# A change to a kernel

A Trainium2 kernel in Tile for eight cores. Each change is traced through the code before it is run; then its result is given, and at the end why.

## The inputs

From the reference program:

~~~python
D_MODEL = 1024
BATCH = 1
SEQ = 512
DEPTH = 2
D_MIX = D_MODEL
GROUP = D_MIX // 4
HEAD_DIM = 64
N_HEADS = GROUP // HEAD_DIM
D_IN = 10 * GROUP
CONV_WIDTH = 31
RET_CHUNK = 128
RET_ROT_THETA = 10000.0
MOBA_BLOCK = 256
MOBA_TOPK = 3
MOBA_QCHUNK = 64
ROPE_THETA = 500000.0
ROT_DIM = HEAD_DIM // 4
POOL_WINDOWS = (2, 4, 8, 16)
POOL_GROUP = GROUP // len(POOL_WINDOWS)
D_FF = -(-8 * D_MODEL // (3 * 256)) * 256
NEG = -1e30
kernel_name = "hybrid_parallel_conv_ret_moba_pool"
_drawn_inputs = setup_float32
def setup_float32(seed: int = 0) -> dict:
    key = jax.random.key(0)
    ks = jax.random.split(key, 24)
    f32 = jnp.float32
    nrm = lambda k, shp, sc: jax.random.normal(k, shp, f32) * sc
    L = DEPTH
    return {
        "x": nrm(ks[0], (BATCH, SEQ, D_MODEL), 1.0),
        "attn_pre_g": 1.0 + nrm(ks[1], (L, D_MODEL), 0.05),
        "w_in": nrm(ks[2], (L, D_MODEL, D_IN), D_MODEL ** -0.5),
        "conv_w": nrm(ks[3], (L, CONV_WIDTH, GROUP), CONV_WIDTH ** -0.5),
        "conv_b": nrm(ks[4], (L, GROUP), 0.02),
        "conv_ln_g": 1.0 + nrm(ks[5], (L, GROUP), 0.05),
        "conv_ln_b": nrm(ks[6], (L, GROUP), 0.02),
        "ret_gn_g": 1.0 + nrm(ks[7], (L, GROUP), 0.05),
        "ret_gn_b": nrm(ks[8], (L, GROUP), 0.02),
        "pool_w": nrm(ks[9], (L, len(POOL_WINDOWS), POOL_GROUP, POOL_GROUP), POOL_GROUP ** -0.5),
        "pool_b": nrm(ks[10], (L, GROUP), 0.02),
        "pool_scale": 1.0 + nrm(ks[11], (L, GROUP), 0.1),
        "w_out": nrm(ks[12], (L, D_MIX, D_MODEL), D_MIX ** -0.5),
        "attn_post_g": 1.0 + nrm(ks[13], (L, D_MODEL), 0.05),
        "ffn_pre_g": 1.0 + nrm(ks[14], (L, D_MODEL), 0.05),
        "w_gate": nrm(ks[15], (L, D_MODEL, D_FF), D_MODEL ** -0.5),
        "w_up": nrm(ks[16], (L, D_MODEL, D_FF), D_MODEL ** -0.5),
        "w_down": nrm(ks[17], (L, D_FF, D_MODEL), D_FF ** -0.5),
        "ffn_post_g": 1.0 + nrm(ks[18], (L, D_MODEL), 0.05),
    }
def setup_float32(seed=0):
    import zlib
    import numpy as np
    out = dict(_drawn_inputs(seed))
    spreads = {}
    factors = {'conv_ln_b': 4.734, 'ret_gn_b': 5.349, 'pool_b': 2.938}
    for name, (base, spread) in spreads.items():
        noise = np.random.default_rng([zlib.crc32(name.encode()), seed]).standard_normal(out[name].shape)
        drawn = base * np.exp(spread * noise) if base else spread * noise
        out[name] = __import__('jax').numpy.asarray(drawn.astype(out[name].dtype))
    for name, factor in factors.items():
        out[name] = (out[name] * factor).astype(out[name].dtype)
    return out
def setup_inputs():
    return {k: jnp.asarray(v).astype(jnp.bfloat16) for k, v in setup_float32(0).items()}
~~~

## The kernel

This version passes the check below. Parts that the changes do not touch are left out, as marked.

~~~python
import ml_dtypes
import numpy as np
import concourse.bass as bass
from concourse import mybir
BF = mybir.dt.bfloat16
F32 = mybir.dt.float32
ACT = mybir.ActivationFunctionType
ALU = mybir.AluOpType
GROUPS = [list(range(8))]
AX = ("core_a", "core_b", "hbm")
HX = ("core_b", "hbm")
D = 1024
S = 512
T = 64
L = 2
FF = 352
MT = (128, 128, 96)
HP = (1, 2, 2, 3)
SPLIT = ((0, 5), (5, 8))
PIECES = (3, 2, 2, 1)
P0 = 32
LN_EXP = "natural_log_exp_and_others"
SILU = "silu_and_others"
OFF = {}
# ... lines 25 to 29 left out
NB = _o
CB1 = OFF["dec"][0]
NF = 6
# ... lines 33 to 46 left out
def _tables():
# ... lines 48 to 51 left out
    for c in range(8):
        ret = c < 4
        h = c % 4
        def put(name, val):
            o, w = OFF[name]
            tb[c, : val.shape[0], o : o + val.shape[1]] = val
# ... lines 58 to 64 left out
        R = np.zeros((64, 64))
# ... lines 66 to 103 left out
def _static():
    t = np.zeros((128, 192), np.float32)
    t[:, 0:128] = np.eye(128)
    sel = np.zeros((31, 4, 8))
    for r in range(4):
        for j in range(8):
            i = 30 - 4 * j - r
            if i >= 0:
                sel[i, r, j] = 0.5
    t[0:31, 128:160] = sel.reshape(31, 32)
    t[:, 160:192] = np.tile(np.eye(32), (4, 1))
    return t.astype(ml_dtypes.bfloat16)
def kernel(tc, ins, outs):
# ... lines 117 to 124 left out
    ET = mybir.EngineType
# ... lines 126 to 133 left out
    ):
        def bank(name, dt=F32, shape=(128, 512)):
            return pp.tile(list(shape), dt, name=name, tag="bank")
        st = wp.tile([128, 192], BF, name="st")
        pid = sy.partition_id()
        xrow = wp.tile([64, D], BF, name="xrow")
        a.dma_start(out=xrow[:], in_=ins["x"][0])
        a.dma_start(out=st[:], in_=ts[:, :])
        vecA = wp.tile([16, 128], BF, name="vecA")
# ... lines 143 to 145 left out
        cf = wp.tile([128, NF], F32, name="cf")
        cb = wp.tile([128, NB], BF, name="cb")
        def C(name, rows=128):
            o, w = OFF[name]
            return cb[0:rows, o : o + w]
        def ccol(i, rows=128):
            return cf[0:rows, i : i + 1]
        vec1 = wp.tile([56, 128], BF, name="vec1")
        vec2 = wp.tile([10, 64], BF, name="vec2")
        v.memset(vec2[:], 0.0)
        wpool = wp.tile([64, L, 64], BF, name="wpool")
        g.dma_start(out=wpool[:], in_=ins["pool_w"].rearrange("l o c d -> (o c) l d"))
        cwr = wp.tile([31, L, 32], BF, name="cwr")
# ... lines 159 to 165 left out
        for l in range(L):
            W_in.append(wp.tile([128, 8, 384], BF, name=f"win{l}"))
            W_c.append(wp.tile([128, 2, D], BF, name=f"wc{l}"))
            W_o.append(wp.tile([128, 8, D], BF, name=f"wo{l}"))
            W_g.append(wp.tile([128, 8, 2 * FF], BF, name=f"wg{l}"))
            W_d.append(wp.tile([128, 3, D], BF, name=f"wd{l}"))
        def load_in(l, segs=(0, 1, 2, 3), conv=True):
            w = W_in[l]
            src = ins["w_in"][l].rearrange("(k p) c -> p k c", p=128)
            for s_ in segs:
                c = (0, 64, 128, 256)[s_]
                sy.dma_start(out=w[:, :, c : c + 64], in_=src[:, :, bass.ds(hbase + 256 * s_, 64)])
            for s_ in range(2 if conv else 0):
                sy.dma_start(out=w[:, :, 320 + 32 * s_ : 352 + 32 * s_], in_=src[:, :, bass.ds(cbase + 256 * s_, 32)])
        def load_out(l):
            src = ins["w_out"][l]
            sy.dma_start(out=W_c[l][:], in_=src[0:256, :].rearrange("(s p) d -> p s d", p=128))
            sy.dma_start(out=W_o[l][0:64, :, :], in_=src[256:768, :].rearrange("(s p) d -> p s d", p=64))
            sy.dma_start(out=W_o[l][64:128, 0:4, :], in_=src[768:1024, :].rearrange("(s p) d -> p s d", p=64))
        def load_gate(l):
            sy.dma_start(out=W_g[l][:, :, 0:FF], in_=ins["w_gate"][l].rearrange("(k p) f -> p k f", p=128))
        def load_ffn(l):
            wu = ins["w_up"][l].rearrange("(k p) f -> p k f", p=128)
            sy.dma_start(out=W_g[l][:, :, FF + 32 : 2 * FF], in_=wu[:, :, 0:320])
            sy.dma_start(out=W_g[l][:, :, FF : FF + 32], in_=wu[:, :, 320:FF])
            sy.dma_start(out=W_d[l][:, 0:2, :], in_=ins["w_down"][l, 0:256, :].rearrange("(m p) d -> p m d", p=128))
            sy.dma_start(out=W_d[l][0:96, 2, :], in_=ins["w_down"][l, 256:352, :])
# ... lines 193 to 198 left out
        ones_rms = wp.tile([128, 128], BF, name="ones_rms")
        v.memset(ones_rms[:], 1.0 / D)
        eps6 = wp.tile([128, 1], F32, name="eps6")
        v.memset(eps6[:], 1e-6)
        eps5 = wp.tile([64, 1], F32, name="eps5")
        v.memset(eps5[:], 1e-5)
        zrow = wp.tile([1, 128], BF, name="zrow")
        v.memset(zrow[:], 0.0)
        wrm = wp.tile([128, 512], BF, name="wrm")
        v.memset(wrm[:], 0.0)
        Ka = wp.tile([128, S], BF, name="Ka")
        v.memset(Ka[64:128, :], 0.0)
        Qa = wp.tile([128, S], BF, name="Qa")
        v.memset(Qa[64:128, :], 0.0)
        VE = wp.tile([128, 4, 128], BF, name="VE")
        v.memset(VE[:, :, 64:128], 1.0)
        H4 = wp.tile([128, P0 + S], BF, name="H4")
        v.memset(H4[:, 0 : P0 + 4], 0.0)
        def warm(n):
            wb = bank("wb")
            for _ in range(n):
                pe.matmul(wb[:], ones_rms[:], wrm[:], start=True, stop=True)
        warm(5)
        ptx = bank("ptx", BF, (128, 8, T))
        for k in range(8):
            pe.transpose(ptx[:, k, :], xrow[:, 128 * k : 128 * k + 128], ident[0:64, 0:64])
        x0 = ap.tile([128, 8, T], F32, name="x0")
        pvA = bank("pvA", BF, (128, 16))
        pe.transpose(pvA[:], vecA[:], ident[0:16, 0:16])
        gcolA = wp.tile([128, L, 8], F32, name="gcolA")
        v.tensor_copy(gcolA[:], pvA[:].rearrange("p (l k) -> p l k", l=L))
        gcol = wp.tile([128, 56], F32, name="gcol")
        vcol = wp.tile([64, 10], F32, name="vcol")
        gnc = wp.tile([64, 4], F32, name="gnc")
        pbs = wp.tile([64, 2], F32, name="pbs")
        cvb = wp.tile([128, 2], F32, name="cvb")
        v.memset(cvb[:], 0.0)
        Wdiag = [wp.tile([128, 8, 32], BF, name=f"wdg{l}") for l in range(L)]
        def setup_conv():
            for l in range(L):
                pw = bank("pw", F32, (128, 8))
                for r in range(4):
                    pe.matmul(pw[32 * r : 32 * r + 32, :], cwr[:, l, :], st[0:31, 128 + 8 * r : 136 + 8 * r],
                              start=True, stop=True)
                wc = tp.tile([128, 8], F32, name=f"wcv{l}")
                a.activation(wc[:], pw[:], ACT.Copy)
                v.tensor_tensor(
                    Wdiag[l][:], st[:, 160:192].unsqueeze(1).to_broadcast([128, 8, 32]),
                    wc[:].unsqueeze(2).to_broadcast([128, 8, 32]), op=ALU.mult)
        def setup_vec():
            pv2 = bank("pv2", BF, (64, 10))
            pe.transpose(pv2[:], vec2[:], ident[0:10, 0:10])
            a.activation(vcol[:], pv2[:], ACT.Copy)
            v.tensor_scalar(gnc[:], vcol[:, 0:4], ccol(3, 64), None, op0=ALU.mult)
            v.tensor_tensor(pbs[:], vcol[:, 4:6], vcol[:, 6:8], op=ALU.mult)
            v.tensor_copy(cvb[0:32, :], vcol[0:32, 8:10])
        def fold_a(l, both=False):
            px = bank("px", BF, (64, 8, 128))
            for k in range(8):
                pe.transpose(px[:, k, :], W_in[l][:, k, 256:320], ident)
            wx = t4.tile([64, 8, 128], BF, name="wx", tag="t4")
            if both:
                v.tensor_copy(wx[:, 0:4, :], px[:, 0:4, :])
                v.tensor_copy(wx[:, 4:8, :], px[:, 4:8, :])
            else:
                a.activation(wx[:], px[:], ACT.Copy)
            return wx
        def fold_b(l, wx):
            pxw = bank("pxw", F32, (128, 8, 64))
            for k in range(8):
                pe.matmul(pxw[:, k, :], wx[:, k, :], wpool[:, l, :], start=True, stop=True)
            return pxw
        def centre(l):
            vs = tp.tile([128, 8], F32, name="vs")
            wv = W_in[l][:, :, 128:192]
            v.reduce_sum(vs[:], wv, axis=mybir.AxisListType.X)
            v.tensor_scalar(vs[:], vs[:], ccol(3), -1.0 / 64, op0=ALU.mult, op1=ALU.mult)
            g.tensor_tensor(wv, wv, vs[:].unsqueeze(2).to_broadcast([128, 8, 64]), op=ALU.add)
        def rstd_of(parts, dt=F32):
            sq = t2p.tile([128, 8, T], BF, name="sq", tag="t2")
            ms = bank("ms", F32, (128, T))
            for src, k0, n in parts:
                a.activation(sq[:, k0 : k0 + n, :], src, ACT.Square)
                for k in range(k0, k0 + n):
                    pe.matmul(ms[:], ones_rms[:], sq[:, k, :], start=(k == 0), stop=(k == 7))
            lg = tp.tile([128, T], F32, name="lg")
            a.activation(lg[:], ms[:], ACT.Ln, bias=eps6[:])
            rs = tp.tile([128, T], dt, name=f"rs{dt}")
            a.activation(rs[:], lg[:], ACT.Exp, scale=-0.5)
            return rs, ms
        def halves(t):
            return [(t[:, lo:hi, :], lo, hi - lo) for lo, hi in SPLIT]
        def gb(which, l, lo=0, n=8):
            ga = gcolA[:, l, :] if which == 0 else gcol[:, 16 * (which - 1) + 8 * l : 16 * (which - 1) + 8 * l + 8]
            return ga[:, lo : lo + n].unsqueeze(2).to_broadcast([128, n, T])
        def send_h(xg, rs, nm):
            hs = [ap.tile([128, w_, 8, T], BF, name=f"h{nm}_{i}") for i, w_ in enumerate(HP)]
            mine = [tp.tile([128, w_, T], BF, name=f"hm{i}") for i, w_ in enumerate(HP)]
            with tc.collective(replica_groups=GROUPS, shared_outs=[h[:] for h in hs], sems=4, stream="ag") as cc:
                k0 = 0
                for i, w_ in enumerate(HP):
                    v.tensor_tensor(mine[i][:], xg[:, k0 : k0 + w_, :],
                                    rs[:].unsqueeze(1).to_broadcast([128, w_, T]), op=ALU.mult)
                    k0 += w_
                    inc = cc.remote_dma_broadcast_einops(hs[i][:], mine[i][:], remote_sem=cc.sems[i],
                                                         repeat="R p k t -> S p k R t")
                    cc.wait_inc(cc.sems[i], inc, acquire=[hs[i][:]])
            hk = []
            for i, w_ in enumerate(HP):
                hk += [hs[i][:, j] for j in range(w_)]
            return hs, hk, mine
        def prep(x, gb1, gb2):
            xa = ap.tile([128, 8, T], BF, name="xa")
            v.scalar_tensor_tensor(xa[:], x, 2.0, gb1, op0=ALU.mult, op1=ALU.mult)
            xb_ = ap.tile([128, 8, T], BF, name="xb_")
            v.tensor_tensor(xb_[:], x, gb2, op=ALU.mult)
            return xa, xb_
        def gsquare(w1, l1):
            gq = wp.tile([128, 8, 128], BF, name=f"gq{w1}{l1}")
            c = 16 * (w1 - 1) + 8 * l1
            a.activation(gq[:], gcol[:, c : c + 8].unsqueeze(2).to_broadcast([128, 8, 128]), ACT.Square,
                         scale=1.0 / 32)
            return gq
        def fuse(parts, xt, Ae, xab, w1, l1, gq, gg, nm, nwarm):
            xa, xb_ = xab
            sq = t2p.tile([128, 8, T], BF, name="sq", tag="t2")
            zx = t2p.tile([128, 8, T], BF, name="zx", tag="t2")
            ms, mx, mc = bank("ms", F32, (128, T)), bank("mx", F32, (128, T)), bank("mc", F32, (128, T))
            zgg = t2p.tile([128, 8, T], BF, name="zgg", tag="t2")
            for src, k0, n in parts:
                a.activation(sq[:, k0 : k0 + n, :], src, ACT.Square)
                v.tensor_tensor(zx[:, k0 : k0 + n, :], src, xa[:, k0 : k0 + n, :], op=ALU.mult)
                for k in range(k0, k0 + n):
                    pe.matmul(ms[:], ones_rms[:], sq[:, k, :], start=(k == 0), stop=(k == 7))
            for src, k0, n in parts:
                for k in range(k0, k0 + n):
                    pe.matmul(mc[:], gq[:, k, :], sq[:, k, :], start=(k == 0), stop=(k == 7))
                for k in range(k0, k0 + n):
                    pe.matmul(mx[:], ones_rms[:], zx[:, k, :], start=(k == 0), stop=(k == 7))
            warm(nwarm)
            def zg2(i):
                src, k0, n = parts[i]
                v.tensor_tensor(zgg[:, k0 : k0 + n, :], src, gg[:, k0 : k0 + n].unsqueeze(2).to_broadcast([128, n, T]),
                                op=ALU.mult)
            def small(n, dt=F32):
                return tp.tile([128, T], dt, name=n)
            lg, s_, r_, lq, q_ = small("lg"), small("s_", BF), small("r_"), small("lq"), small("q_", BF)
            tA, tC, t1, t2, rb = small("tA"), small("tC"), small("t1"), small("t2s"), small("rb", BF)
            ws = t2p.tile([128, 8, T], BF, name="ws", tag="t2")
            w2 = t2p.tile([128, 8, T], BF, name="w2", tag="t2")
            a.activation(lg[:], ms[:], ACT.Ln, bias=eps6[:])
            a.activation(s_[:], lg[:], ACT.Exp, scale=0.5)
            a.activation(r_[:], lg[:], ACT.Exp, scale=-0.5)
            zg2(0)
            v.scalar_tensor_tensor(tA[:], ms[:], 1e-6, Ae[:], op0=ALU.add, op1=ALU.mult)
            v.tensor_tensor(tC[:], tA[:], mc[:], op=ALU.add)
            v.tensor_tensor(t1[:], mx[:], s_[:], op=ALU.mult)
            v.tensor_tensor(t2[:], t1[:], tC[:], op=ALU.add)
            g.tensor_tensor(ws[:], xb_[:], s_[:].unsqueeze(1).to_broadcast([128, 8, T]), op=ALU.mult)
            a.activation(lq[:], t2[:], ACT.Ln)
            a.activation(q_[:], lq[:], ACT.Exp, scale=-0.5)
            zg2(1)
            for lo, hi in ((0, 3), (3, 8)):
                v.tensor_tensor(w2[:, lo:hi, :], ws[:, lo:hi, :], zgg[:, lo:hi, :], op=ALU.add)
            hs, hk, _ = send_h(w2, q_, nm)
            zg = t2p.tile([128, 8, T], BF, name="zg", tag="t2")
            for src, k0, n in parts:
                v.tensor_tensor(zg[:, k0 : k0 + n, :], src, gb(w1, l1, k0, n), op=ALU.mult)
            v.tensor_copy(rb[:], r_[:])
            tt = t2p.tile([128, 8, T], BF, name="tt", tag="t2")
            v.tensor_tensor(tt[:], zg[:], rb[:].unsqueeze(1).to_broadcast([128, 8, T]), op=ALU.mult)
            xn = ap.tile([128, 8, T], F32, name=f"x{nm}{l1}")
            v.tensor_tensor(xn[:], xt[:], tt[:], op=ALU.add)
            r2_, An = small("r2_"), tp.tile([128, T], F32, name=f"Ae{nm}")
            v.tensor_tensor(r2_[:], r_[:], r_[:], op=ALU.mult)
            v.tensor_tensor(An[:], t2[:], r2_[:], op=ALU.mult)
            return hs, hk, xn, An
        def residual(parts, xt, which, l, nm, nwarm, dt=F32):
            zg = t2p.tile([128, 8, T], BF, name="zg", tag="t2")
            rs, _ = rstd_of(parts, BF)
            warm(nwarm)
            for src, k0, n in parts:
                v.tensor_tensor(zg[:, k0 : k0 + n, :], src, gb(which, l, k0, n), op=ALU.mult)
            tt = t2p.tile([128, 8, T], BF, name="tt", tag="t2")
            xn = ap.tile([128, 8, T], dt, name=f"x{nm}{l}")
            for lo, hi in SPLIT:
                v.tensor_tensor(tt[:, lo:hi, :], zg[:, lo:hi, :], rs[:].unsqueeze(1).to_broadcast([128, hi - lo, T]),
                                op=ALU.mult)
            for lo, hi in SPLIT:
                v.tensor_tensor(xn[:, lo:hi, :], xt[:, lo:hi, :], tt[:, lo:hi, :], op=ALU.add)
            return xn
        xt = x0
        for l in range(L):
            if l == 0:
                rs, ms = rstd_of(halves(ptx))
                warm(3)
                setup_conv()
                a.preload_act_table_set(SILU)
                wx = fold_a(0)
                warm(2)
                xg = t4.tile([128, 8, T], F32, name="xg", tag="t4")
                v.tensor_tensor(xg[:], ptx[:], gb(0, 0), op=ALU.mult)
                hs, hk, mine = send_h(xg, rs, "a")
                v.tensor_copy(W_in[0][0:1, 0, 128:129], mine[3][0:1, 0, 0:1])
                v.tensor_copy(x0[:], ptx[:])
                Ae = tp.tile([128, T], F32, name="Ae0")
                v.tensor_scalar(Ae[:], ms[:], 1e-6, None, op0=ALU.add)
                load_in(0, (2,), False)
                for lo, hi in ((0, CB1), (CB1, NB)):
                    sy.dma_start(out=cb[:, lo:hi], in_=tb[bass.ds(pid * 128, 128), lo:hi])
            if l == 1:
                g.tensor_copy(W_g[1][0:1, 0, 0:1], hs[3][0:1, 0, 0, 0:1])
                load_gate(1)
                load_ffn(1)
            if l == 0:
                g.tensor_copy(W_c[0][0:1, 0, 0:1], hs[3][0:1, 0, 0, 0:1])
                load_out(0)
            W = W_in[l]
            psC, psA, psV = bank("psC"), bank("psA"), bank("psV", F32, (128, 4, 128))
            for k in range(8):
                if l == 0 and k == 2:
                    pxw = fold_b(0, wx)
                    v.tensor_copy(W[:, :, 192:256], pxw[:])
                if l == 0 and k == 3:
                    pv1 = bank("pv1", BF, (128, 56))
                    pe.transpose(pv1[:], vec1[:], ident[0:56, 0:56])
                    a.activation(gcol[:], pv1[:], ACT.Copy)
                    gqm, gqf = gsquare(1, 0), None
                    ggm = wp.tile([128, 16], F32, name="ggm")
                    v.tensor_tensor(ggm[:], gcol[:, 0:16], gcol[:, 16:32], op=ALU.mult)
                    ggf = wp.tile([128, 8], F32, name="ggf")
                    v.tensor_tensor(ggf[:], gcol[:, 32:40], gcolA[:, 1, :], op=ALU.mult)
                    xab = prep(x0[:], gb(1, 0), gb(2, 0))
                if l == 0 and k == 5:
                    setup_vec()
                    centre(0)
                pe.matmul(psA[:], W[:, k, 0:128], hk[k], start=(k == 0), stop=(k == 7))
                pe.matmul(psC[:], W[:, k, 256:384], hk[k], start=(k == 0), stop=(k == 7))
            if l:
                a.preload_act_table_set(SILU)
            th = t4.tile([32, S], F32, name="th", tag="t4")
            a.activation(th[:], psC[96:128, :], ACT.Tanh, scale=0.5)
            X = t2p.tile([128, S], BF, name="X", tag="t2")
            v.tensor_copy(X[:], psA[:])
            t1 = t2p.tile([128, S], BF, name="t1", tag="t2")
            v.tensor_tensor(t1[:], X[:], C("cos"), op=ALU.mult)
            v.scalar_tensor_tensor(H4[0:32, P0 : P0 + S], th[:], 1.0, psC[64:96, :], op0=ALU.add, op1=ALU.mult)
            a.activation(H4[32:64, P0 + 1 : P0 + S], H4[0:32, P0 : P0 + S - 1], ACT.Copy)
            for r in range(2, 4):
                g.tensor_copy(H4[32 * r : 32 * r + 32, P0 + r : P0 + S], H4[0:32, P0 : P0 + S - r])
            s1 = t2p.tile([64, S], BF, name="s1", tag="t2")
            a.activation(s1[:], psC[0:64, :], ACT.Silu)
            def vmm(i):
                for k in range(8):
                    pe.matmul(psV[:, i, :], hk[k][:, 2 * i : 2 * i + 2, :], W[:, k, 128:256],
                              start=(k == 0), stop=(k == 7))
            if l:
                vmm(0)
                vmm(1)
            psR = bank("psR")
            pe.matmul(psR[:], C("rt"), X[:], start=True, stop=True)
            for i in range(2 if l else 0, 4):
                vmm(i)
            t2 = t2p.tile([128, S], BF, name="t2", tag="t2")
            v.tensor_tensor(t2[:], psR[:], C("sin"), op=ALU.mult)
            v.tensor_tensor(Qa[0:64, :], t1[0:64, :], t2[0:64, :], op=ALU.add)
            v.tensor_tensor(Ka[0:64, :], t1[64:128, :], t2[64:128, :], op=ALU.add)
            U = t2p.tile([128, 4, 64], BF, name="U", tag="t2")
            a.activation(U[:], psV[:, :, 64:128], ACT.Copy)
            a.activation(VE[:, :, 0:64], psV[:, :, 0:64], ACT.Copy)
            a.preload_act_table_set(LN_EXP)
            m4 = tp.tile([128, 4], F32, name="m4")
            for i in range(4):
                n = 128 * (i + 1)
                ps = bank("psS")
                pe.matmul(ps[:, 0:n], Qa[:, 128 * i : n], Ka[:, 0:n], start=True, stop=False)
                pe.matmul(ps[:, n - 128 : n], ident, C("mq"), start=False, stop=True)
                v.reduce_max(m4[:, i : i + 1], ps[:, 0:n], axis=mybir.AxisListType.X)
            mb = tp.tile([128, 4, 128], BF, name="mb")
            v.tensor_scalar(mb[:], m4[:].unsqueeze(2).to_broadcast([128, 4, 128]), ccol(2), None, op0=ALU.mult)
            psK = bank("psK")
            for j in range(8):
                c = 32 * (j % 4)
                pe.matmul(psK[c : c + 32, :], Wdiag[l][:, j, :], H4[:, P0 - 4 * j : P0 - 4 * j + S],
                          start=(j < 4), stop=(j >= 4), skip_group_check=True)
            cv = t2p.tile([128, S], BF, name="cv", tag="t2")
            a.activation(cv[:], psK[:], ACT.Identity, bias=cvb[:, l : l + 1])
            psT, E_, R_ = [], [], []
            BL = (((0, 0),), ((1, 0), (3, 384)), ((2, 0),))
            for blocks in BL:
                ps = bank("psT")
                for ib, (j, c0) in enumerate(blocks):
                    pe.matmul(ps[:, c0 : c0 + S - 128 * j], Ka[:, 128 * j : 128 * j + 128], Qa[:, 128 * j : S],
                              start=(ib == 0), stop=False, skip_group_check=True)
                    pe.matmul(ps[:, c0 : c0 + 128], ident, C("mt"), start=False, stop=False, skip_group_check=True)
                psT.append(ps)
                E_.append(t2p.tile([128, S], BF, name="E", tag="t2"))
                R_.append(t2p.tile([128, S], BF, name="Rr", tag="t2"))
            for b, blocks in enumerate(BL):
                for j, c0 in blocks:
                    for i in range(j, 4):
                        cq = c0 + 128 * (i - j)
                        pe.matmul(psT[b][:, cq : cq + 128], mb[:, i, :], ident, start=False, stop=True,
                                  skip_group_check=True)
            psP = bank("psP")
            for j in range(4):
                n = min(143, S - 128 * j)
                pe.matmul(psP[0:64, 128 * j : 128 * j + n], U[:, j, :], C("a0" if j == 0 else "a1")[:, 0:n],
                          start=(j == 0), stop=(j == 3), skip_group_check=True)
            yp = t2p.tile([128, S], BF, name="yp", tag="t2")
            G1 = t2p.tile([64, S], BF, name="G1", tag="t2")
            v.tensor_scalar(G1[:], s1[:], gnc[:, l : l + 1], ccol(4, 64), op0=ALU.mult, op1=ALU.add)
            B1 = t2p.tile([64, S], BF, name="B1", tag="t2")
            v.tensor_scalar(B1[:], s1[:], gnc[:, 2 + l : 3 + l], None, op0=ALU.mult)
            Y = ap.tile([128, 8, T], BF, name="Y")
            CR = ap.tile([128, 8, T], BF, name="CR")
            Yp = ap.tile([128, 8, T], BF, name="Yp")
            with tc.collective(replica_groups=GROUPS, shared_outs=[Y[:], CR[:], Yp[:]], sems=3, stream="a2a") as cc:
                inc = cc.remote_dma_broadcast_einops(
                    CR[:], cv[:].rearrange("p (s t) -> p s t", s=8), remote_sem=cc.sems[0], rearrange="R p S t -> S p R t")
                cc.wait_inc(cc.sems[0], inc, acquire=[CR[:]])
                if l == 0:
                    g.tensor_copy(W_g[0][0:1, 0, 0:1], CR[0:1, 0, 0:1])
                    load_gate(0)
                psO = bank("psO")
                NW = (512, 512, 256)
                def do_e(b):
                    a.activation(E_[b][:, 0 : NW[b]], psT[b][:, 0 : NW[b]], ACT.Exp, scale=ccol(0), bias=ccol(1))
                def do_r(b):
                    v.tensor_tensor(R_[b][:, 0 : NW[b]], psT[b][:, 0 : NW[b]],
                                    C("dec")[:, 512 * b : 512 * b + NW[b]], op=ALU.mult)
                def pv(t, j, c0, first=False, last=False):
                    pe.matmul(psO[:, 128 * j : S], VE[:, j, :], t[:, c0 : c0 + S - 128 * j], start=first, stop=last)
                do_e(0)
                do_r(2)
                do_e(1)
                do_r(0)
                do_e(2)
                do_r(1)
                a.activation(yp[64:128, :], psP[0:64, :], ACT.Identity, scale=vcol[0:64, 6 + l : 7 + l],
                             bias=pbs[:, l : l + 1])
                inc = cc.remote_dma_broadcast_einops(
                    Yp[64:128], yp[64:128, :].rearrange("p (s t) -> p s t", s=8), remote_sem=cc.sems[1],
                    rearrange="R p S t -> S p R t")
                cc.wait_inc(cc.sems[1], inc, acquire=[Yp[64:128]])
                pv(E_[0], 0, 0, first=True)
                pv(R_[2], 2, 0)
                psL = bank("psL", F32, (T, 256))
                for s_ in range(8):
                    pe.matmul(psL[:, 32 * s_ : 32 * s_ + 32], CR[:, s_, :], st[:, 160:192], start=True, stop=True)
                pv(E_[1], 1, 0)
                pv(E_[1], 3, 384)
                pv(R_[0], 0, 0)
                pv(E_[2], 2, 0)
                pv(R_[1], 1, 0)
                pv(R_[1], 3, 384, last=True)
                bst = tp.tile([T, 6], F32, name="bst")
                v.bn_stats(bst[:], psL[:])
                mv = tp.tile([T, 2], F32, name="mv")
                v.bn_aggr(mv[:], bst[:])
                warm(2)
                l3 = tp.tile([T, 1], F32, name="l3")
                a.activation(l3[:], mv[:, 1:2], ACT.Ln, bias=eps5[:])
                sqo = t2p.tile([128, S], BF, name="sqo", tag="t2")
                a.activation(sqo[:], psO[:], ACT.Square)
                r3 = tp.tile([T, 1], F32, name="r3")
                a.activation(r3[:], l3[:], ACT.Exp, scale=-0.5)
                psW = bank("psW")
                pe.matmul(psW[0:64, :], C("ones_l"), sqo[:], start=True, stop=True)
                warm(4)
                oG = t2p.tile([64, S], BF, name="oG", tag="t2")
                ln2 = t4.tile([64, S], F32, name="ln2", tag="t4")
                a.activation(ln2[:], psW[0:64, :], ACT.Ln, bias=ccol(5, 64))
                r2 = t2p.tile([64, S], BF, name="r2", tag="t2")
                a.activation(r2[:], ln2[:], ACT.Exp, scale=-0.5)
                xh = t2p.tile([T, 256], BF, name="xh", tag="t2")
                v.tensor_scalar(xh[:], psL[:], mv[:, 0:1], r3[:], op0=ALU.subtract, op1=ALU.mult)
                v.tensor_tensor(oG[:], psO[0:64, :], G1[:], op=ALU.mult)
                psY = bank("psY", BF, (128, 2, T))
                for c2 in range(2):
                    pe.transpose(psY[:, c2, :], xh[:, 128 * c2 : 128 * c2 + 128], ident[0:64, 0:64])
                xb = tp.tile([128, 2, T], F32, name="xb")
                cl = tp.tile([128, 2, T], F32, name="cl")
                for c2 in range(2):
                    v.tensor_scalar(xb[:, c2, :], psY[:, c2, :], gcol[:, 48 + 2 * l + c2 : 49 + 2 * l + c2],
                                    gcol[:, 52 + 2 * l + c2 : 53 + 2 * l + c2], op0=ALU.mult, op1=ALU.add)
                v.tensor_scalar(cl[:], xb[:], -40.0, None, op0=ALU.max)
                yr = t2p.tile([64, S], BF, name="yr", tag="t2")
                v.tensor_tensor(yr[:], oG[:], r2[:], op=ALU.mult)
                ya = t2p.tile([64, S], BF, name="ya", tag="t2")
                v.tensor_tensor(ya[:], yr[:], B1[:], op=ALU.add)
                inc = cc.remote_dma_broadcast_einops(
                    Y[0:64], ya[:].rearrange("p (s t) -> p s t", s=8), remote_sem=cc.sems[2], rearrange="R p S t -> S p R t")
# ... lines 592 to 596 left out
            e1 = tp.tile([128, 2, T], F32, name="e1")
            a.activation(e1[:], cl[:], ACT.Exp, scale=-1.0)
            e2 = tp.tile([128, 2, T], F32, name="e2")
            a.activation(e2[:], e1[:], ACT.Ln, bias=1.0)
            e3 = tp.tile([128, 2, T], F32, name="e3")
            a.activation(e3[:], e2[:], ACT.Exp, scale=-1.0)
            yc = tp.tile([128, 2, T], BF, name="yc")
            v.tensor_tensor(yc[:], xb[:], e3[:], op=ALU.mult)
            zs = [bank(f"z{c}", F32, (128, 4, T)) for c in "ab"]
            for z in zs:
                pe.matmul(z[:], zrow[:], C("cos", 1)[:, 0:256].rearrange("p (k t) -> p k t", k=4), start=True, stop=False,
                          skip_group_check=True)
            warm(6)
            def zmm(dt, w_, y_, last=False):
                pe.matmul(zs[dt // 4][:, dt % 4, :], w_[..., 128 * dt : 128 * dt + 128], y_, start=False, stop=last,
                          skip_group_check=True)
            for c2 in range(2):
                for dt in range(8):
                    zmm(dt, W_c[l][:, c2, :], yc[:, c2, :])
            for s_ in range(4):
                for dt in range(8):
                    zmm(dt, W_o[l][:, s_, :], Y[:, s_, :])
            for dt in range(8):
                for s_ in range(4, 8):
                    zmm(dt, W_o[l][0:64, s_, :], Y[0:64, s_, :], last=(s_ == 7))
            hs, hk, xt, Ae = fuse([(zs[0][:], 0, 4), (zs[1][:], 4, 4)], xt if l else x0, Ae, xab, 1, l, gqm,
                                  ggm[:, 8 * l : 8 * l + 8], "f", 10)
            a.preload_act_table_set(SILU)
            if l == 0:
                xab = prep(xt[:], gb(3, 0), gb(0, 1))
                gqf, gqm = gsquare(3, 0), gsquare(1, 1)
            if l == 0:
                g.tensor_copy(W_in[1][0:1, 0, 128:129], hs[3][0:1, 0, 0, 0:1])
                load_in(1)
                load_out(1)
            fts = [ap.tile([128, S], BF, name=f"ft{m}") for m in range(3)]
            pd0 = []
            order = (0, 2, 1)
            def dmm(pd, dt, m):
                mw = MT[m]
                pe.matmul(pd[:], W_d[l][0:mw, m, 128 * dt : 128 * dt + 128], fts[m][0:mw, :],
                          start=(m == order[0]), stop=(m == order[2]))
            for m in (0, 2, 1):
                pg, pu = bank("pg"), bank("pu")
                if m < 2:
                    for k in range(8):
                        pe.matmul(pg[:], W_g[l][:, k, 128 * m : 128 * m + 128], hk[k], start=(k == 0), stop=(k == 7))
                        pe.matmul(pu[:], W_g[l][:, k, FF + 32 + 128 * m : FF + 160 + 128 * m], hk[k],
                                  start=(k == 0), stop=(k == 7))
                    sg = t4.tile([128, S], F32, name="sg", tag="t4")
                    a.activation(sg[:], pg[:], ACT.Silu)
                    v.tensor_tensor(fts[m][:], sg[:], pu[:], op=ALU.mult)
                    continue
                for k in range(8):
                    pe.matmul(pg[:], W_g[l][:, k, 256 : FF + 32], hk[k], start=(k == 0), stop=(k == 7))
                for k in range(8):
                    c = 64 * (k % 2)
                    pe.matmul(pu[c : c + 64, :], W_g[l][:, k, FF + 288 : 2 * FF], hk[k], start=(k < 2), stop=(k >= 6),
                              skip_group_check=True)
                sg = t4.tile([128, S], F32, name="sg", tag="t4")
                a.activation(sg[0:96, :], pg[0:96, :], ACT.Silu)
                v.tensor_tensor(fts[m][64:96, :], sg[64:96, :], pg[96:128, :], op=ALU.mult)
                ua = t4.tile([64, S], F32, name="ua", tag="t4")
                a.activation(ua[:], pu[64:128, :], ACT.Copy)
                ub = t4.tile([64, S], F32, name="ub", tag="t4")
# ... lines 662 to 670 left out
            rr = [ap.tile([128, 8, w_, T], BF, name=f"rr_{i}") for i, w_ in enumerate(PIECES)]
            with tc.collective(replica_groups=GROUPS, shared_outs=[r[:] for r in rr], sems=4, stream="rs") as cc:
                dt = 0
                for i, w_ in enumerate(PIECES):
                    sb = ap.tile([128, 8, w_, T], BF, name=f"sb_{i}")
# ... lines 676 to 695 left out
                NA = PIECES[0] + PIECES[1]
# ... lines 697 to 714 left out
        every = [ap.tile([64, 8, 128 * w_], BF, name=f"every{i}") for i, w_ in enumerate(HP)]
        fin = [tp.tile([64, 128 * w_], BF, name=f"fin{i}") for i, w_ in enumerate(HP)]
# ... lines 717 to 729 left out
        k0 = 0
# ... lines 731 to 735 left out
~~~

## The check

Each version is built for the chip and then run in the instruction-level simulator with its race detector on. The run must end, and the outputs must be finite and agree with the reference within bounds. A version can fail by a data race, a semaphore race, a deadlock, NaN or inf, wrong values, a read of memory that it has not written, or a refusal by the build. The simulator fills memory that was never written with NaN and refuses most reads of bytes that still belong to an earlier tile. Tile gives a tile its slot at its first write; tiles of one tag take their slots in the order in which the code first writes them, while other ready work may be reordered; a deadlock over slots is found when the kernel is built.

## Change 1, to the kernel above

~~~diff
--- before.py
+++ after.py
@@ -325,9 +325,14 @@
             zx = t2p.tile([128, 8, T], BF, name="zx", tag="t2")
             ms, mx, mc = bank("ms", F32, (128, T)), bank("mx", F32, (128, T)), bank("mc", F32, (128, T))
             zgg = t2p.tile([128, 8, T], BF, name="zgg", tag="t2")
-            for src, k0, n in parts:
+            def zg2(i):
+                src, k0, n = parts[i]
+                v.tensor_tensor(zgg[:, k0 : k0 + n, :], src, gg[:, k0 : k0 + n].unsqueeze(2).to_broadcast([128, n, T]),
+                                op=ALU.mult)
+            for i, (src, k0, n) in enumerate(parts):
                 a.activation(sq[:, k0 : k0 + n, :], src, ACT.Square)
                 v.tensor_tensor(zx[:, k0 : k0 + n, :], src, xa[:, k0 : k0 + n, :], op=ALU.mult)
+                zg2(i)
                 for k in range(k0, k0 + n):
                     pe.matmul(ms[:], ones_rms[:], sq[:, k, :], start=(k == 0), stop=(k == 7))
             for src, k0, n in parts:
@@ -336,10 +341,6 @@
                 for k in range(k0, k0 + n):
                     pe.matmul(mx[:], ones_rms[:], zx[:, k, :], start=(k == 0), stop=(k == 7))
             warm(nwarm)
-            def zg2(i):
-                src, k0, n = parts[i]
-                v.tensor_tensor(zgg[:, k0 : k0 + n, :], src, gg[:, k0 : k0 + n].unsqueeze(2).to_broadcast([128, n, T]),
-                                op=ALU.mult)
             def small(n, dt=F32):
                 return tp.tile([128, T], dt, name=n)
             lg, s_, r_, lq, q_ = small("lg"), small("s_", BF), small("r_"), small("lq"), small("q_", BF)
@@ -349,15 +350,15 @@
             a.activation(lg[:], ms[:], ACT.Ln, bias=eps6[:])
             a.activation(s_[:], lg[:], ACT.Exp, scale=0.5)
             a.activation(r_[:], lg[:], ACT.Exp, scale=-0.5)
-            zg2(0)
             v.scalar_tensor_tensor(tA[:], ms[:], 1e-6, Ae[:], op0=ALU.add, op1=ALU.mult)
             v.tensor_tensor(tC[:], tA[:], mc[:], op=ALU.add)
             v.tensor_tensor(t1[:], mx[:], s_[:], op=ALU.mult)
             v.tensor_tensor(t2[:], t1[:], tC[:], op=ALU.add)
-            g.tensor_tensor(ws[:], xb_[:], s_[:].unsqueeze(1).to_broadcast([128, 8, T]), op=ALU.mult)
+            for eng, lo, hi in ((g, 5, 8), (v, 0, 5)):
+                eng.tensor_tensor(ws[:, lo:hi, :], xb_[:, lo:hi, :], s_[:].unsqueeze(1).to_broadcast([128, hi - lo, T]),
+                                  op=ALU.mult)
             a.activation(lq[:], t2[:], ACT.Ln)
             a.activation(q_[:], lq[:], ACT.Exp, scale=-0.5)
-            zg2(1)
             for lo, hi in ((0, 3), (3, 8)):
                 v.tensor_tensor(w2[:, lo:hi, :], ws[:, lo:hi, :], zgg[:, lo:hi, :], op=ALU.add)
             hs, hk, _ = send_h(w2, q_, nm)
@@ -391,14 +392,13 @@
         for l in range(L):
             if l == 0:
                 rs, ms = rstd_of(halves(ptx))
-                warm(3)
+                warm(4)
+                xg = t4.tile([128, 8, T], F32, name="xg", tag="t4")
+                v.tensor_tensor(xg[:], ptx[:], gb(0, 0), op=ALU.mult)
+                hs, hk, mine = send_h(xg, rs, "a")
                 setup_conv()
                 a.preload_act_table_set(SILU)
                 wx = fold_a(0)
-                warm(2)
-                xg = t4.tile([128, 8, T], F32, name="xg", tag="t4")
-                v.tensor_tensor(xg[:], ptx[:], gb(0, 0), op=ALU.mult)
-                hs, hk, mine = send_h(xg, rs, "a")
                 v.tensor_copy(W_in[0][0:1, 0, 128:129], mine[3][0:1, 0, 0:1])
                 v.tensor_copy(x0[:], ptx[:])
                 Ae = tp.tile([128, T], F32, name="Ae0")
@@ -436,18 +436,19 @@
                 pe.matmul(psC[:], W[:, k, 256:384], hk[k], start=(k == 0), stop=(k == 7))
             if l:
                 a.preload_act_table_set(SILU)
-            th = t4.tile([32, S], F32, name="th", tag="t4")
+            X = t2p.tile([128, S], BF, name="X", tag="t2")
+            a.activation(X[:], psA[:], ACT.Copy)
+            th = t2p.tile([32, S], BF, name="th", tag="t2")
             a.activation(th[:], psC[96:128, :], ACT.Tanh, scale=0.5)
-            X = t2p.tile([128, S], BF, name="X", tag="t2")
-            v.tensor_copy(X[:], psA[:])
+            ca = t2p.tile([32, S], BF, name="ca", tag="t2")
+            a.activation(ca[:], psC[64:96, :], ACT.Copy)
             t1 = t2p.tile([128, S], BF, name="t1", tag="t2")
             v.tensor_tensor(t1[:], X[:], C("cos"), op=ALU.mult)
-            v.scalar_tensor_tensor(H4[0:32, P0 : P0 + S], th[:], 1.0, psC[64:96, :], op0=ALU.add, op1=ALU.mult)
-            a.activation(H4[32:64, P0 + 1 : P0 + S], H4[0:32, P0 : P0 + S - 1], ACT.Copy)
+            g.scalar_tensor_tensor(H4[0:32, P0 : P0 + S], th[:], 1.0, ca[:], op0=ALU.add, op1=ALU.mult)
+            s1 = t2p.tile([64, S], BF, name="s1", tag="t2")
+            a.activation(s1[:], psC[0:64, :], ACT.Silu)
             for r in range(2, 4):
                 g.tensor_copy(H4[32 * r : 32 * r + 32, P0 + r : P0 + S], H4[0:32, P0 : P0 + S - r])
-            s1 = t2p.tile([64, S], BF, name="s1", tag="t2")
-            a.activation(s1[:], psC[0:64, :], ACT.Silu)
             def vmm(i):
                 for k in range(8):
                     pe.matmul(psV[:, i, :], hk[k][:, 2 * i : 2 * i + 2, :], W[:, k, 128:256],
@@ -466,6 +467,7 @@
             U = t2p.tile([128, 4, 64], BF, name="U", tag="t2")
             a.activation(U[:], psV[:, :, 64:128], ACT.Copy)
             a.activation(VE[:, :, 0:64], psV[:, :, 0:64], ACT.Copy)
+            a.activation(H4[32:64, P0 + 1 : P0 + S], H4[0:32, P0 : P0 + S - 1], ACT.Copy)
             a.preload_act_table_set(LN_EXP)
             m4 = tp.tile([128, 4], F32, name="m4")
             for i in range(4):
@@ -476,13 +478,6 @@
                 v.reduce_max(m4[:, i : i + 1], ps[:, 0:n], axis=mybir.AxisListType.X)
             mb = tp.tile([128, 4, 128], BF, name="mb")
             v.tensor_scalar(mb[:], m4[:].unsqueeze(2).to_broadcast([128, 4, 128]), ccol(2), None, op0=ALU.mult)
-            psK = bank("psK")
-            for j in range(8):
-                c = 32 * (j % 4)
-                pe.matmul(psK[c : c + 32, :], Wdiag[l][:, j, :], H4[:, P0 - 4 * j : P0 - 4 * j + S],
-                          start=(j < 4), stop=(j >= 4), skip_group_check=True)
-            cv = t2p.tile([128, S], BF, name="cv", tag="t2")
-            a.activation(cv[:], psK[:], ACT.Identity, bias=cvb[:, l : l + 1])
             psT, E_, R_ = [], [], []
             BL = (((0, 0),), ((1, 0), (3, 384)), ((2, 0),))
             for blocks in BL:
@@ -494,22 +489,38 @@
                 psT.append(ps)
                 E_.append(t2p.tile([128, S], BF, name="E", tag="t2"))
                 R_.append(t2p.tile([128, S], BF, name="Rr", tag="t2"))
-            for b, blocks in enumerate(BL):
-                for j, c0 in blocks:
+            psK = bank("psK")
+            for j in range(8):
+                c = 32 * (j % 4)
+                pe.matmul(psK[c : c + 32, :], Wdiag[l][:, j, :], H4[:, P0 - 4 * j : P0 - 4 * j + S],
+                          start=(j < 4), stop=(j >= 4), skip_group_check=True)
+            cv = t2p.tile([128, S], BF, name="cv", tag="t2")
+            a.activation(cv[:], psK[:], ACT.Identity, bias=cvb[:, l : l + 1])
+            NW = (512, 512, 256)
+            def do_r(b):
+                v.tensor_tensor(R_[b][:, 0 : NW[b]], psT[b][:, 0 : NW[b]],
+                                C("dec")[:, 512 * b : 512 * b + NW[b]], op=ALU.mult)
+            def maxima(b):
+                for j, c0 in BL[b]:
                     for i in range(j, 4):
                         cq = c0 + 128 * (i - j)
                         pe.matmul(psT[b][:, cq : cq + 128], mb[:, i, :], ident, start=False, stop=True,
                                   skip_group_check=True)
+            do_r(1)
+            do_r(2)
+            maxima(0)
             psP = bank("psP")
             for j in range(4):
                 n = min(143, S - 128 * j)
                 pe.matmul(psP[0:64, 128 * j : 128 * j + n], U[:, j, :], C("a0" if j == 0 else "a1")[:, 0:n],
                           start=(j == 0), stop=(j == 3), skip_group_check=True)
+            maxima(1)
+            maxima(2)
             yp = t2p.tile([128, S], BF, name="yp", tag="t2")
             G1 = t2p.tile([64, S], BF, name="G1", tag="t2")
-            v.tensor_scalar(G1[:], s1[:], gnc[:, l : l + 1], ccol(4, 64), op0=ALU.mult, op1=ALU.add)
+            g.tensor_scalar(G1[:], s1[:], gnc[:, l : l + 1], ccol(4, 64), op0=ALU.mult, op1=ALU.add)
             B1 = t2p.tile([64, S], BF, name="B1", tag="t2")
-            v.tensor_scalar(B1[:], s1[:], gnc[:, 2 + l : 3 + l], None, op0=ALU.mult)
+            g.tensor_scalar(B1[:], s1[:], gnc[:, 2 + l : 3 + l], None, op0=ALU.mult)
             Y = ap.tile([128, 8, T], BF, name="Y")
             CR = ap.tile([128, 8, T], BF, name="CR")
             Yp = ap.tile([128, 8, T], BF, name="Yp")
@@ -521,59 +532,52 @@
                     g.tensor_copy(W_g[0][0:1, 0, 0:1], CR[0:1, 0, 0:1])
                     load_gate(0)
                 psO = bank("psO")
-                NW = (512, 512, 256)
                 def do_e(b):
                     a.activation(E_[b][:, 0 : NW[b]], psT[b][:, 0 : NW[b]], ACT.Exp, scale=ccol(0), bias=ccol(1))
-                def do_r(b):
-                    v.tensor_tensor(R_[b][:, 0 : NW[b]], psT[b][:, 0 : NW[b]],
-                                    C("dec")[:, 512 * b : 512 * b + NW[b]], op=ALU.mult)
                 def pv(t, j, c0, first=False, last=False):
                     pe.matmul(psO[:, 128 * j : S], VE[:, j, :], t[:, c0 : c0 + S - 128 * j], start=first, stop=last)
                 do_e(0)
-                do_r(2)
+                do_r(0)
                 do_e(1)
-                do_r(0)
                 do_e(2)
-                do_r(1)
+                pv(E_[0], 0, 0, first=True)
+                pv(R_[1], 1, 0)
+                pv(R_[1], 3, 384)
+                pv(R_[2], 2, 0)
+                pv(R_[0], 0, 0)
+                psL = bank("psL", F32, (T, 256))
+                for s_ in range(8):
+                    pe.matmul(psL[:, 32 * s_ : 32 * s_ + 32], CR[:, s_, :], st[:, 160:192], start=True, stop=True)
+                pv(E_[1], 1, 0)
+                pv(E_[1], 3, 384)
+                pv(E_[2], 2, 0, last=True)
+                bst = tp.tile([T, 6], F32, name="bst")
+                v.bn_stats(bst[:], psL[:])
+                mv = tp.tile([T, 2], F32, name="mv")
+                v.bn_aggr(mv[:], bst[:])
+                l3 = tp.tile([T, 1], F32, name="l3")
+                a.activation(l3[:], mv[:, 1:2], ACT.Ln, bias=eps5[:])
+                r3 = tp.tile([T, 1], F32, name="r3")
+                a.activation(r3[:], l3[:], ACT.Exp, scale=-0.5)
+                sqo = t2p.tile([128, S], BF, name="sqo", tag="t2")
+                a.activation(sqo[:], psO[:], ACT.Square)
                 a.activation(yp[64:128, :], psP[0:64, :], ACT.Identity, scale=vcol[0:64, 6 + l : 7 + l],
                              bias=pbs[:, l : l + 1])
                 inc = cc.remote_dma_broadcast_einops(
                     Yp[64:128], yp[64:128, :].rearrange("p (s t) -> p s t", s=8), remote_sem=cc.sems[1],
                     rearrange="R p S t -> S p R t")
                 cc.wait_inc(cc.sems[1], inc, acquire=[Yp[64:128]])
-                pv(E_[0], 0, 0, first=True)
-                pv(R_[2], 2, 0)
-                psL = bank("psL", F32, (T, 256))
-                for s_ in range(8):
-                    pe.matmul(psL[:, 32 * s_ : 32 * s_ + 32], CR[:, s_, :], st[:, 160:192], start=True, stop=True)
-                pv(E_[1], 1, 0)
-                pv(E_[1], 3, 384)
-                pv(R_[0], 0, 0)
-                pv(E_[2], 2, 0)
-                pv(R_[1], 1, 0)
-                pv(R_[1], 3, 384, last=True)
-                bst = tp.tile([T, 6], F32, name="bst")
-                v.bn_stats(bst[:], psL[:])
-                mv = tp.tile([T, 2], F32, name="mv")
-                v.bn_aggr(mv[:], bst[:])
-                warm(2)
-                l3 = tp.tile([T, 1], F32, name="l3")
-                a.activation(l3[:], mv[:, 1:2], ACT.Ln, bias=eps5[:])
-                sqo = t2p.tile([128, S], BF, name="sqo", tag="t2")
-                a.activation(sqo[:], psO[:], ACT.Square)
-                r3 = tp.tile([T, 1], F32, name="r3")
-                a.activation(r3[:], l3[:], ACT.Exp, scale=-0.5)
+                warm(1)
                 psW = bank("psW")
                 pe.matmul(psW[0:64, :], C("ones_l"), sqo[:], start=True, stop=True)
-                warm(4)
+                xh = t2p.tile([T, 256], BF, name="xh", tag="t2")
+                v.tensor_scalar(xh[:], psL[:], mv[:, 0:1], r3[:], op0=ALU.subtract, op1=ALU.mult)
                 oG = t2p.tile([64, S], BF, name="oG", tag="t2")
+                v.tensor_tensor(oG[:], psO[0:64, :], G1[:], op=ALU.mult)
                 ln2 = t4.tile([64, S], F32, name="ln2", tag="t4")
                 a.activation(ln2[:], psW[0:64, :], ACT.Ln, bias=ccol(5, 64))
                 r2 = t2p.tile([64, S], BF, name="r2", tag="t2")
                 a.activation(r2[:], ln2[:], ACT.Exp, scale=-0.5)
-                xh = t2p.tile([T, 256], BF, name="xh", tag="t2")
-                v.tensor_scalar(xh[:], psL[:], mv[:, 0:1], r3[:], op0=ALU.subtract, op1=ALU.mult)
-                v.tensor_tensor(oG[:], psO[0:64, :], G1[:], op=ALU.mult)
                 psY = bank("psY", BF, (128, 2, T))
                 for c2 in range(2):
                     pe.transpose(psY[:, c2, :], xh[:, 128 * c2 : 128 * c2 + 128], ident[0:64, 0:64])
@@ -606,7 +610,7 @@
             for z in zs:
                 pe.matmul(z[:], zrow[:], C("cos", 1)[:, 0:256].rearrange("p (k t) -> p k t", k=4), start=True, stop=False,
                           skip_group_check=True)
-            warm(6)
+            warm(9)
             def zmm(dt, w_, y_, last=False):
                 pe.matmul(zs[dt // 4][:, dt % 4, :], w_[..., 128 * dt : 128 * dt + 128], y_, start=False, stop=last,
                           skip_group_check=True)
~~~

### Trace

1. Hunks in order.
 - `fuse`: `zg2` (writes `zgg`, tag t2) moves into the first parts loop. `ws` (t2) splits into g on 5:8 and v on 0:5.
 - Start of layer 0: `warm(4)`, then `xg` (t4) and `send_h`, now ahead of `setup_conv`/`fold_a`; `warm(2)` goes.
 - Projections: `X` is copied by ACT. `th` becomes BF in t2. New `ca` (t2, [32,512]) holds `psC[64:96]`. The gate product moves to g, and `s1` is written before the g copies.
 - The ACT copy into `H4[32:64]` moves after `VE`.
 - `psK`/`cv` move after the three `psT` score groups.
 - `do_r(1)` and `do_r(2)` now precede the maxima matmuls. `maxima(b)` is split around `psP`. `G1`, `B1` go to g.
 - Collective part: pv order, `yp` and its send later, `l3`/`r3` before `sqo`, `xh`/`oG` earlier, warm counts changed.
 - `warm(6)` becomes `warm(9)`.

2. `zgg`. Does each half have a writer before `w2` reads it? For the mixer call, `parts` is `(zs[0],0,4),(zs[1],4,4)`: i=0 writes 0:4 and i=1 writes 4:8. `w2` reads 0:3 and 3:8 afterwards. First writes in t2 remain sq, zx, zgg, ws, w2. ACT Square and two DVE operations read the same `zs` bank, and Tile's tracking of same-bank accesses separates the engines. The FFN call is left out; the old calls `zg2(0)` and `zg2(1)` limit a working list to two parts, which the loop covers.

3. `ws` split. g writes 5:8 and v writes 0:5: together eight blocks, disjoint. `xb_` and `s_` are SBUF tiles, so g touches no PSUM. The second `w2` piece, 3:8, reads bytes from both engines, and both are recorded dependencies. Both DVE inputs start at partition 0, so the Trainium skill's warning on inputs in different quadrants does not apply.

4. Layer 0 start. Does `xg` have its inputs? `ptx` is transposed and `gcolA` copied before the loop; `rs` comes from `rstd_of`. Everything `send_h` takes exists. `mine[3]` is still written before `v.tensor_copy(W_in[0][0:1, 0, 128:129], ...)`. In t4, `xg` now precedes `wx`. `xg` dies with the four products in `send_h`; `wx` lives to `fold_b` at k==2. With even two slots nothing waits backwards, and the older tile is now the short-lived one. On PE, `fold_a` still precedes the matmuls that wait for `hk`, and `setup_conv` needs only `cwr` and `st`. Nothing in it feeds the broadcast, so no cycle across cores appears.

5. Projections. Is each operand legal? `ca` reads `psC[64:96]` on ACT and lands at partitions 0:32; `th` reads 96:128 likewise. The product `g.scalar_tensor_tensor(H4[0:32, ...], th[:], 1.0, ca[:], ...)` has three SBUF operands at partition 0. That is what the rule that GpSimd cannot touch PSUM requires, and the reason for `ca`. The Trainium skill does not say whether this instruction exists on GpSimd; this remains a small build risk.

6. Values there. `th` in bf16 near 1 errs by about 2^-9, so 1+tanh is off by about 0.002 at the most and the half-weighted gate by 0.001. `ca` rounds relatively by at most 2^-8. `H4` was already bf16. The added error is of the size of existing roundings.

7. `H4`. Who writes every row group before `psK`? g writes 0:32, ACT copies it to 32:64, g copies to 64:96 and 96:128. All stand before the moved `psK` matmuls. The g copies read partitions of other Q7 cores (0:32 into 64:96); a semaphore is needed between Pool instructions, as the Trainium skill warns, and Tile inserts it for the recorded RAW. In row group r the columns left of P0+r stay from the memset. In layer 1 the rewriting waits for the layer 0 `psK` reads.

8. `do_r` before maxima. Does `R_[1]` lose a needed term? The maxima add `mb[:, i, :]`, and `mb` is `m4` times `ccol(2)`. `_tables` is left out, so the columns are not visible. The structure decides: `psO` receives both E and R terms on every core. In a retention head R is linear in the scores, and a subtracted row maximum would have spoiled the passing version; the scale there must be zero. In a MoBA head the R term must vanish, so `dec` is zero, and zero times a score or a -1e30 mask is still zero. `R_[0]` still comes after its maxima, with the same result on either kind of head.

9. PSUM state for that read. `psT[1]`: j=1 covers 0:384 with start, j=3 covers 384:512 without start, whose bits that start cleared, so it overwrites. All 512 columns are written before `do_r(1)`; `psT[2]` has 0:256, exactly `NW[2]`. The group has had no stop yet. The Trainium skill says hardware allows a synchronised read of a partial sum in mid-group, and last_mm has no effect. VectorE reading changes no bits, so `maxima(1)` adds correctly. Its matmuls wait for `do_r(1)` through the WAR dependence. A simulator check on open groups is conceivable, but these matmuls carry `skip_group_check=True`.

10. A cycle among these? V: `mb`, then do_r(1), do_r(2). PE: scores, `psK`, maxima(0) (needs `mb`), `psP`, maxima(1), maxima(2). ACT: `cv`, then E0, E1, E2. V's do_r(0) needs maxima(0). Every wait points backwards in the code.

11. Banks. Around `psL` the possible holders are psT×3, psP, psO and psL: six, with `psK` freed by `cv`. `psP` now lives until `yp`, after Square; then `wb` and `psW` follow. By that time all three psT have been read by their E and R, as the pv matmuls need both. Holders are psP, psO, psL, wb, psW: five. The earlier version held psT×3 + psP + psO + psL too. No tightening.

12. t2 slots. New order: X, th, ca, t1, s1, t2, U, cv, R1, R2, G1, B1, E0, R0, E1, E2, sqo, yp. At E2 the long-lived ones are cv, six E/R, G1, B1: nine. Previously `yp` was first written before any pv, making ten. Now `sqo` follows every pv, so E and R can free slots. The early stretch reaches seven. A suspicion that `th` and `ca` overflow the tag therefore closes without knowing `bufs`.

13. psO order. `pv(E_[0], 0, 0, first=True)` covers 0:512 and starts; the seven others add, and E2 carries last. All eight terms E0, E1×2, E2, R0, R1×2, R2 appear once. The psL matmuls between them use another bank.

14. Collective. ACT does `l3`, which needs `psL` and so every core's `CR`, before `yp`. Could cores wait on each other? The CR send takes its data from `cv`, ahead of any of this. So CR arrives everywhere, then Yp goes out. Semaphores 0, 1, 2 keep one send and one wait each. `Y[0:64]` and `Yp[64:128]` lines are partly left out and unaltered.

15. g's `G1` and `B1` read SBUF `s1` and fp32 pointer scalars `gnc`, `cf`: same dtype, and `setup_vec` writes `gnc` earlier. `oG` on v has one PSUM input. `xh` needs `mv` and `r3`, both earlier.

16. Weighing. No fault was found that is met on any schedule. The riskiest new access is `do_r(1)` reading `psT[1]` in mid-group; the single-start coverage of 512 columns and the `ccol(2)` scale close it. Residual doubts are the GpSimd form of the three-operand instruction and rounding. The forecast is that the version passes.

Verdict before the run: it passes the check (chance of passing: 80 in 100).

### Result

The version was refused by the build.

~~~text
ValueError: I-349: Engine Pool is invalid for TensorScalarPtr instruction. Must be DVE. A scalar_tensor_tensor runs only on the Vector engine (DVE), and the compiler refuses the program. Use nc.vector.scalar_tensor_tensor
~~~

## Trying a fix

Step 5 named this build risk: the message (I-349) refuses Engine Pool for `scalar_tensor_tensor`, which `g.scalar_tensor_tensor(H4[0:32, ...], th[:], 1.0, ca[:], ...)` requests. The repair moves that line to `v` and keeps `ca`. The other printed calls use `v` already; `G1` and `B1` use `tensor_scalar`, not the refused form.

~~~diff
--- before.py
+++ after.py
@@ -445,5 +445,5 @@
             t1 = t2p.tile([128, S], BF, name="t1", tag="t2")
             v.tensor_tensor(t1[:], X[:], C("cos"), op=ALU.mult)
-            g.scalar_tensor_tensor(H4[0:32, P0 : P0 + S], th[:], 1.0, ca[:], op0=ALU.add, op1=ALU.mult)
+            v.scalar_tensor_tensor(H4[0:32, P0 : P0 + S], th[:], 1.0, ca[:], op0=ALU.add, op1=ALU.mult)
             s1 = t2p.tile([64, S], BF, name="s1", tag="t2")
             a.activation(s1[:], psC[0:64, :], ACT.Silu)
~~~

The instruction now runs on the engine that the message names, with `th`, `ca` and `H4` all in SBUF from partition 0. The formula, rounding and tiles stay the same, and Tile orders the later `H4` copies behind it. The remaining risk is hidden by the first refusal: `G1` and `B1` on Pool with pointer scalars, or the moved `do_r` reads. Both look sound, so a pass is likely. Chance of passing: 82 in 100.

The patched version passed the check.

The run confirms that moving this one line from Pool to the Vector engine cures the fault for the check, and that `G1`, `B1` and the moved `do_r` reads get through it too; the patched version was not run on a chip. It gives up the gate product's move to Pool, while `ca` stays as an extra copy. No other printed line asks Pool for this operation.

## Why change 1 failed

The rule that decides the case comes from the message: a `scalar_tensor_tensor` runs only on the Vector engine, wherever its operands lie. Keeping them in SBUF satisfies the separate rule that GpSimd cannot reach PSUM and does not make the instruction legal. Before the change the gate product was issued on `v`, and that engine choice protected it.

On a chip. The build refuses this version, so no program exists and nothing reaches a chip.

The trace in hindsight. Step 5 went wrong. It reached the very line and asked whether each operand is legal, but it checked only memory and start partitions; whether the engine accepts the instruction was left as a small build risk, and step 16 kept it as a residual doubt beside a forecast of a pass. The printed code held a hint, though no proof: every other printed `scalar_tensor_tensor` is on `v` (`prep`, `tA` in `fuse`, the old gate product), while before the change the printed Pool calls are only `tensor_copy`, `tensor_tensor` and DMA. A first use of an instruction on an engine deserved more weight.

Step 15 has a like gap: for the move of `G1` and `B1` to `g.tensor_scalar` it checks only operands. The patched version keeps those lines and passed, so the build accepts them. Step 7 misplaces the Q7 cores: a Pool instruction counts them from the start partition of the operand, so the copies read 0:32 with the same cores that were to write it in the product. Its conclusion, that the copies come after the product, is unaffected.

To carry over. When a change moves an operation from the Vector engine to GpSimd, check that the instruction itself is allowed there, apart from whether its operands lie in SBUF: `scalar_tensor_tensor` is Vector-only, while `tensor_tensor` and `tensor_scalar` passed on Pool here.
